# A change to a kernel

A Trainium2 kernel in Tile. Each change is traced through the code before it is run; then its result is given, and at the end why.

## The inputs

From the reference program:

~~~python
D_MODEL = 2048
BATCH = 1
SEQ = 256
DEPTH = 1
CHUNK = 64
QUERY_BLOCK = 128
SB_HEADS = 8
SB_HEAD_DIM = 128
MLA_HEADS = 8
MLA_NOPE_DIM = 128
MLA_ROPE_DIM = 64
MLA_V_DIM = 128
MLA_Q_RANK = 768
MLA_KV_RANK = 512
N_BRANCHES = 2
D_FF = -(-8 * D_MODEL // (3 * 256)) * 256
ROPE_THETA = 10000.0
NORM_EPS = 1e-6
NEG_INF = -1e30
SB_WIDTH = SB_HEADS * SB_HEAD_DIM
MLA_QK_DIM = MLA_NOPE_DIM + MLA_ROPE_DIM
IN_WIDTHS = [SB_WIDTH, SB_WIDTH, SB_WIDTH, MLA_Q_RANK, MLA_KV_RANK, MLA_ROPE_DIM, N_BRANCHES * D_MODEL]
D_IN = int(sum(IN_WIDTHS))
IN_OFFSETS = [int(o) for o in np.cumsum(IN_WIDTHS)[:-1]]
DA_HEADS = 4
DA_HD = 64
DA_W = DA_HEADS * 2 * DA_HD
SW_HEADS = 8
SW_KV = 2
SW_HD = 64
WINDOW = 128
SW_QW = SW_HEADS * SW_HD
SW_KW = SW_KV * SW_HD
MB_HEADS = 8
MB_HD = 64
MB_W = MB_HEADS * MB_HD
MB_BLOCK = 256
MB_TOPK = 3
MB_CHUNK = 32
Q_BLOCK = 128
N_BUCKETS = 32
MAX_DIST = 128
N_ATT_HEADS = DA_HEADS + SW_HEADS + MB_HEADS
N_BRANCH = 3
D_FF_2 = 5632
CONV_W = 3
def setup_inputs(seed=0):
    out = dict(first_inputs(seed))
    for name, value in second_inputs(seed + 1).items():
        if name != "x":
            out[name + "_2"] = value
    return out
def setup_inputs(seed=0):
    import zlib
    import numpy as np
    out = dict(_drawn_inputs(seed))
    spreads = {}
    factors = {'lam_q1_2': 153.881,
     'lam_k1_2': 2.769,
     'diff_subln_g_2': 18.718,
     'sinks_2': 44.238,
     'pre_mix_g_2': 3.103,
     'post_mix_g_2': 5.252,
     'pre_ffn_g_2': 4.31,
     'post_ffn_g_2': 68.028,
     'conv_b_2': 4.388,
     'lam_q2_2': 8.0,
     'lam_k2_2': 7.381}
    for name, (base, spread) in spreads.items():
        noise = np.random.default_rng([zlib.crc32(name.encode()), seed]).standard_normal(out[name].shape)
        drawn = base * np.exp(spread * noise) if base else spread * noise
        out[name] = __import__('jax').numpy.asarray(drawn.astype(out[name].dtype))
    for name, factor in factors.items():
        out[name] = (out[name] * factor).astype(out[name].dtype)
    return out
~~~

## The kernel

This version passes the check below. Parts that the changes do not touch are left out, as marked.

~~~python
import math
from contextlib import ExitStack
import numpy as np
import concourse.bass as bass
import concourse.bacc as bacc
import concourse.tile as tile
from concourse import mybir
from concourse.bass_utils import run_bass_kernel_spmd
F32 = mybir.dt.float32
F32R = mybir.dt.float32r
BF16 = mybir.dt.bfloat16
I32 = mybir.dt.int32
AF = mybir.ActivationFunctionType
OP = mybir.AluOpType
PSUM = bass.MemoryType.PSUM
P = 128
T = 256
NT = T // P
D = 2048
KD = D // P
FF = 5632
KF = FF // P
EPS = 1e-6
BIG = 1e30
LAM_INIT = 0.8 - 0.6 * math.exp(-0.3 * 0)
MAGIC = 1.5 * 2.0**23
def _two_pi():
    parts, rest = [], 2 * math.pi
    for i in range(4):
        step = 2.0 ** (-9 - 12 * i)
        c = math.floor(rest / step) * step
        parts.append(c)
        rest -= c
    return parts
TWO_PI = _two_pi()
G_BUFS = 64
PIECE = 1024
LOOK_DMA = 7
LOOK_SPLIT = 3
class Groups:
    def __init__(self):
        self.names, self.arrays, self.sizes = {}, {}, {}
    def add(self, key, w, col_groups):
        flat, where, off = [], [], 0
        k = w.shape[0] // P
        w3 = w.reshape(k, P, w.shape[1])
        for cols in col_groups:
            width = sum(b - a for a, b in cols)
            offs = []
            pk = PIECE // width
            for k0 in range(0, k, pk):
                kn = min(pk, k - k0)
                part = np.concatenate([w3[k0 : k0 + kn, :, a:b] for a, b in cols], axis=2)
                flat.append(np.ascontiguousarray(part.transpose(1, 0, 2)).reshape(-1))
                offs.append((off, k0, kn))
                off += P * kn * width
            where.append((width, offs))
        self.arrays["w_" + key] = np.concatenate(flat)
        self.sizes[key] = where
def heads(a, n, step, width, off=0):
    return [(a + i * step + off, a + i * step + off + width) for i in range(n)]
def span(a, n, w=512):
    return [[(a + i * w, a + (i + 1) * w)] for i in range(n)]
def column(v):
    return np.ascontiguousarray(v.reshape(-1, P).T)
def lay_out(x):
    g = Groups()
    w1 = x["w_in"][0]
    g.add(
        "in1",
        w1,
        [[(3072, 3584)], [(3584, 3840), (4352, 4416)], [(3840, 4352)]]
        + span(2048, 2) + span(0, 4, 256) + span(1024, 4, 256) + span(4416, 16, 256),
    )
    uq = [heads(384 * i, 2, 192, 128) for i in range(4)] + [heads(0, 8, 192, 64, 128)]
    g.add("uq", x["w_uq"][0], uq)
    ukv = [heads(h * 256, 2, 256, 128) for h in (0, 2, 4, 6)] + [heads(h * 256, 4, 256, 128, 128) for h in (0, 4)]
    g.add("ukv", x["w_ukv"][0], ukv)
    g.add("osb", x["w_o_sb"][0], span(0, 8, 256))
    g.add("omla", x["w_o_mla"][0], span(0, 8, 256))
    g.add("out1", x["w_out"][0], span(0, 4))
    both = [[(i * P, i * P + P), (FF + i * P, FF + i * P + P)] for i in range(KF)]
    g.add("gu", x["w_gate_up"][0], both)
    g.add("dn1", x["w_down"][0], span(0, 4))
    w2 = x["w_in_2"][0]
    swq = [[(1536 + h * 64, 1536 + h * 64 + 64) for i in ii for h in (i, 4 + i)] for ii in ((0, 1), (2, 3))]
    g.add(
        "in2",
        w2,
        span(0, 4, 256) + span(1024, 1) + swq + [[(2048, 2304)]]
        + span(2304, 4, 256) + span(3328, 1) + span(3840, 24, 256),
# ... lines 92 to 120 left out
    )
    a["lams"] = np.ascontiguousarray(
        np.concatenate([x["lam_q1_2"][0], x["lam_k1_2"][0], x["lam_q2_2"][0], x["lam_k2_2"][0], x["sinks_2"][0]])
    ).reshape(1, -1)
# ... lines 125 to 129 left out
def consts(a):
# ... lines 131 to 139 left out
    a["c_freq"] = np.tile(inv_freq(half)[None, :], (P, 1))
# ... lines 141 to 148 left out
def inv_freq(half):
    bits = FREQ_BITS
    assert len(bits) == half
    return np.array(bits, np.uint32).view(np.float32)
FREQ_BITS = [
# ... lines 154 to 158 left out
BUCKET_EDGES = [
# ... lines 160 to 162 left out
def rel_bucket(d):
    return np.searchsorted(np.array(BUCKET_EDGES), d, side="right") - 1
class Group:
    def __init__(self, key, idx, act, evac, kind="w", pre=None, hook=None, after=None):
        self.key, self.idx, self.act, self.evac = key, idx, act, evac
        self.kind, self.pre, self.hook, self.after = kind, pre, hook, after
        self.twin = self.of = self.ps = self.started = None
class Net:
    def __init__(self, ctx, tc, dram, sizes, colpos, out):
        self.tc, self.nc = tc, tc.nc
        self.dram, self.sizes, self.colpos, self.out = dram, sizes, colpos, out
        pool = lambda name, bufs, **k: ctx.enter_context(tc.tile_pool(name=name, bufs=bufs, **k))
# ... lines 175 to 177 left out
        self.mpool = pool("m", 4)
        self.gpool = pool("g", G_BUFS)
        self.pm = pool("pm", 4, space=PSUM)
        self.pa = pool("pa", 4, space=PSUM)
# ... lines 182 to 186 left out
    def name(self, s):
        self.n += 1
        return f"{s}_{self.n}"
    def g(self, s="g", dt=F32, shape=(P, 512)):
        return self.gpool.tile(list(shape), dt, tag="g", name=self.name(s))
    def pair(self, s):
        t = self.g(s, F32R)
        return t[:, 0:T], t[:, T : 2 * T], t
    def aux(self, s="aux"):
        return self.pa.tile([P, 512], F32, tag="aux", name=self.name(s))
    def small(self, w=2, s="st"):
        t = self.spool.tile([P, 16], F32, tag="st", name=self.name(s))
        return t[:, 0:w]
    def const(self, shape, s, dt=F32):
        return self.cpool.tile(list(shape), dt, name=s)
    def col(self, name, i):
        c = self.colpos[name] + i
        return self.colv[:, c : c + 1]
    def add_side(self, gens):
        self.queue.extend(gens)
    def step(self, width=2):
        while len(self.active) < width and self.queue:
            self.active.append(self.queue.pop(0))
        if self.active:
            gen = self.active.pop(0)
            try:
                next(gen)
                self.active.append(gen)
            except StopIteration:
                pass
    def drain_side(self):
        self.flush_tail()
        while self.active or self.queue:
            self.step()
    def add_tail(self, gen, after=None):
        self.tail.append((gen, after))
    def tail_step(self):
        old, self.tail = self.tail, []
        for gen, after in old:
            try:
                next(gen)
                self.tail.append((gen, after))
            except StopIteration:
                if after:
                    after()
    def flush_tail(self):
        while self.tail:
            self.tail_step()
    def load_piece(self, i):
# ... lines 236 to 244 left out
        raw = self.wpool.tile([P, PIECE], F32, tag="raw", name=self.name("raw"))
# ... lines 246 to 248 left out
    def load_x(self, j):
        for t in range(NT):
            c = slice(j * 512, (j + 1) * 512)
            self.nc.sync.dma_start(self.res[:, t, c], self.dram["x_nat"][:, t, c])
    def split_piece(self, i):
        raw, n, kn, width = self.raws.pop(i)
        hi = self.wpool.tile([P, PIECE], F32R, tag="hi", name=self.name("hi"))
        lo = self.wpool.tile([P, PIECE], F32R, tag="lo", name=self.name("lo"))
        self.nc.scalar.copy(hi[:, :n], raw[:, :n])
        self.nc.vector.tensor_tensor(lo[:, :n], raw[:, :n], hi[:, :n].bitcast(F32), op=OP.subtract)
        self.wts[i] = tuple(t[:, :n].rearrange("p (k c) -> p k c", k=kn) for t in (hi, lo)) + (width,)
    def load_ahead(self, i):
        while self.dma_at < min(len(self.order), i + LOOK_DMA + 1):
            self.load_piece(self.dma_at)
            self.dma_at += 1
    def split_ahead(self, i):
        while self.split_at < min(len(self.order), i + LOOK_SPLIT + 1):
            self.split_piece(self.split_at)
            self.split_at += 1
    def pieces(self, g):
        return len(self.sizes[g.key][g.idx][1])
    def run(self, groups):
# ... lines 271 to 280 left out
        slot = 0
        for i, (g, kp) in enumerate(self.order):
            self.load_ahead(i)
            if kp == 0:
                if g.pre:
                    g.pre()
                g.ps = [self.pm.tile([P, 512], F32, tag="mm", name=self.name("mm")) for _ in range(2)]
# ... lines 288 to 294 left out
                slot += 1
            if last:
                gen = g.evac(g.ps)
                if gen is not None:
                    self.add_tail(gen, g.after)
                elif g.after:
                    g.after()
            self.tail_step()
            self.step()
    def hook_of(self, g):
        return g.hook or (g.of.hook if g.of else None)
    def multiply(self, g, kp, wt, last):
        hi, lo, width = wt
        kn, ps = hi.shape[1], g.ps
        k0 = self.sizes[g.key][g.idx][1][kp][1]
        for kk in range(kn):
            xh, xl, both = g.act(k0 + kk)
            end = last and kk == kn - 1
            jobs = []
            nw = {"w": width // P, "a": 0, "m": 1}[g.kind]
            for n in range(nw):
                cs = slice(n * P, (n + 1) * P)
                jobs.append((n * 512, 2 * T, hi[:, kk, cs], both, False))
                jobs.append((n * 512 + T, T, lo[:, kk, cs], xh, end))
            cn = width - nw * P
            if cn:
                for t in range(NT):
                    ts = slice(t * P, (t + 1) * P)
                    o = t * 512 if g.kind == "a" else 512 + t * cn
                    for w, x in ((hi, xh), (lo, xh), (hi, xl)):
                        jobs.append((o, cn, x[:, ts], w[:, kk, nw * P :], end and x is xl))
            for o, on, lhs, rhs, stop in jobs:
                start = o // 512 not in g.started
                g.started.add(o // 512)
                self.nc.tensor.matmul(
                    ps[o // 512][:, o % 512 : o % 512 + on], lhsT=lhs, rhs=rhs, start=start, stop=stop, skip_group_check=True
                )
class Blocks(Net):
    def setup(self):
        nc, d = self.nc, self.dram
        self.cmat = self.const([P, 768], "cmat")
        self.colv = self.const([P, d["colv"].shape[1]], "colv")
        self.ident = self.cmat[:, 0:128]
        self.low = self.cmat[:, 128:256]
        self.neg1 = self.cmat[:, 256:384]
        self.mla_mask = self.cmat[:, 512:768]
        self.ident_bf = self.const([P, P], "ident_bf", BF16)
        self.strict_bf = self.const([P, P], "strict_bf", BF16)
        self.mhalf = self.const([P, 2], "mhalf")
        self.ones = self.const([P, 1], "ones")
        self.res = self.const([P, NT, D], "res")
        self.rbc = self.const([P, T], "rbc")
        self.rbq = self.const([P, T], "rbq")
        self.sums = self.const([P, NT, 4], "sums")
        self.pos = self.const([P, NT], "pos", I32)
        self.lams = self.const([P, 264], "lams")
        self.freq = self.g("freq")[:, 0:32]
        nc.scalar.preload_act_table_set("trig_and_small")
        nc.sync.dma_start(self.ident, d["c_mat"][:, 0:128])
        nc.scalar.dma_start(self.colv[:, 0:KD], d["colv"][:, 0:KD])
        nc.gpsimd.dma_start(self.pos, d["pos"])
        nc.gpsimd.dma_start(self.freq, d["c_freq"])
        nc.gpsimd.dma_start(self.lams, d["lams"][0:1, :].partition_broadcast(P))
        nc.vector.memset(self.mhalf, -0.5)
        nc.vector.memset(self.ones, 1.0)
    def cast_masks(self):
        self.nc.vector.tensor_copy(self.ident_bf, self.ident)
        self.nc.vector.tensor_copy(self.strict_bf, self.cmat[:, 384:512])
    def rstd(self, ss, n, w=NT):
        y, r = self.small(w), self.small(w, "r")
        self.nc.vector.tensor_scalar(y, ss, 1.0 / n, EPS, op0=OP.mult, op1=OP.add)
        self.nc.gpsimd.tensor_tensor(r, y, self.mhalf[:, 0:w], op=OP.pow)
        return r
    def sum_sq(self, src, acc):
        junk = self.g("junk")
        self.nc.scalar.activation(junk[:, 0 : src.shape[-1]], src, AF.Square, accum_out=acc)
    def stats(self, j):
        for t in range(NT):
            self.sum_sq(self.res[:, t, j * 512 : (j + 1) * 512], self.sums[:, t, j : j + 1])
    def total(self, n):
        ss = self.small()
        self.nc.vector.tensor_reduce(ss, self.sums, axis=mybir.AxisListType.X, op=OP.add)
        return self.rstd(ss, n)
    def diagonal(self, r):
        diag = self.mpool.tile([P, T], F32, tag="m", name=self.name("dg"))
        for t in range(NT):
            self.nc.vector.tensor_scalar(
                diag[:, t * P : (t + 1) * P], self.ident, r[:, t : t + 1], -1.0, op0=OP.mult, op1=OP.mult
            )
        return diag
    def broadcast_r(self, diag, qscale):
        nc = self.nc
        ps = self.aux("rb")
        nc.tensor.matmul(ps[:, 0:T], lhsT=self.neg1, rhs=diag, start=True, stop=True)
        nc.scalar.copy(self.rbc, ps[:, 0:T])
        if qscale is not None:
            nc.vector.tensor_scalar(self.rbq, ps[:, 0:T], qscale, None, op0=OP.mult)
    def split_act(self, dst, src, scale=None):
        nc = self.nc
        hi, lo = dst[0:2]
        if scale is None:
            nc.scalar.copy(hi, src)
            nc.vector.tensor_tensor(lo, src, hi.bitcast(F32), op=OP.subtract)
        else:
            nc.scalar.activation(hi, src, AF.Copy, scale=scale)
            nc.vector.scalar_tensor_tensor(lo, src, scale, hi.bitcast(F32), op0=OP.mult, op1=OP.subtract)
    def normed_tile(self, k, gname):
        ps = self.aux("tr")
        for t in range(NT):
            self.nc.tensor.transpose(ps[:, t * P : (t + 1) * P], self.res[:, t, k * P : (k + 1) * P], self.ident)
        u = self.pair("u")
        self.split_act(u, ps[:, 0:T], self.col(gname, k))
        return u
    def load_rows(self, i):
        self.gain = [self.g("gain") for _ in range(4)]
        for j in range(4):
            src = self.dram["rows"][i : i + 1, j * 512 : (j + 1) * 512].partition_broadcast(P)
            self.nc.gpsimd.dma_start(self.gain[j], src)
    def post_evac(self, j):
        def f(ps):
            tiles = [self.g("mg") for _ in range(NT)]
            for t in range(NT):
                self.sum_sq(ps[t], self.sums[:, t, j : j + 1])
                v = 1 - t
                self.nc.vector.tensor_tensor(tiles[v], ps[v], self.gain[j], op=OP.mult)
            self.gain[j] = None
            self.mg[j] = tiles
        return f
    def residual(self, j, r, t, half=None, dve=True):
        h = self.res[:, t, j * 512 : (j + 1) * 512]
        m = self.mg[j][t]
        if half is not None:
            h, m = (x[:, half * 256 : half * 256 + 256] for x in (h, m))
        if dve:
            self.nc.vector.scalar_tensor_tensor(h, m, r[:, t : t + 1], h, op0=OP.mult, op1=OP.add)
        else:
            self.nc.scalar.activation(m, m, AF.Copy, scale=r[:, t : t + 1])
            self.nc.gpsimd.tensor_tensor(h, h, m, op=OP.add)
    def renorm(self, first, gname, qscale, update=True, twin=None):
        self.u = [None] * KD
        if twin:
            first.twin, twin.of = twin, first
        units = {0: 1, 1: 2, 3: 3} if twin else {0: 1, 2: 2, 4: 3}
        sums = {1: 0, 3: 1, 4: 2, 5: 3}
        def unit(q):
            if update and q == 0:
                for half in range(2):
                    for t in range(NT):
                        self.residual(q, self.rpost, t, half)
            for k in range(4 * q, 4 * q + 4):
                self.u[k] = self.normed_tile(k, gname)
        def pre():
            self.r_ready = False
            if update:
                self.rpost = self.total(D)
            unit(0)
            ready(1)
        def ready(q):
            if update and q < 4:
                self.residual(q, self.rpost, 1, dve=False)
                self.residual(q, self.rpost, 0)
        def late():
            for q in range(4):
                self.stats(q)
                yield
            self.rpre = self.total(D)
            yield from broadcast()
        def broadcast():
            diag = self.diagonal(self.rpre)
            yield
            self.broadcast_r(diag, qscale)
            self.r_ready = True
        def hook(p):
            if p in units:
                unit(units[p])
                ready(units[p] + 1)
            if p == 5 and twin:
                self.add_tail(late())
            if not twin:
                if p in sums:
                    self.stats(sums[p])
                if p == 6:
                    self.rpre = self.total(D)
                if p == 7:
                    self.add_tail(broadcast())
        first.pre, first.hook = pre, hook
    def put_o(self, ps, name, scale=None):
        o = self.pair(name)
        self.split_act(o, ps[:, 0:T], scale)
        return o
    def stick_head(self, h):
        nc = self.nc
        q, k = self.sq[h], self.sk[h]
        v = [self.sv[h // 4][t][:, (h % 4) * P : (h % 4) * P + P] for t in range(NT)]
        z = self.aux("z")
        nc.tensor.matmul(z[:, 0:T], lhsT=k[:, 0:P], rhs=q, start=True, stop=False, skip_group_check=True)
        nc.tensor.matmul(z[:, T:384], lhsT=k[:, P:T], rhs=q[:, P:T], start=False, stop=False, skip_group_check=True)
        for c in (0, T):
            nc.tensor.matmul(z[:, c : c + P], lhsT=self.ident_bf, rhs=self.strict_bf, start=False, stop=False, skip_group_check=True)
        zz = z[:, 0:384]
        a = self.g("a")[:, 0:384]
        nc.scalar.activation(a, zz, AF.Abs)
        nc.scalar.activation(a, a, AF.Exp, scale=-1.0)
        nc.scalar.activation(a, a, AF.Ln, bias=self.ones)
        sp = self.g("sp")[:, 0:384]
        nc.vector.scalar_tensor_tensor(sp, zz, 0.0, a, op0=OP.max, op1=OP.add)
        yield
        nc.tensor.matmul(zz, lhsT=self.low, rhs=sp, start=False, stop=False, skip_group_check=True)
        nc.tensor.matmul(z[:, P:T], lhsT=self.neg1, rhs=sp[:, T:384], start=False, stop=True, skip_group_check=True)
        w = self.g("w")[:, 0:384]
        nc.scalar.activation(w, zz, AF.Exp)
        yield
        self.o_sb[h] = self.put_o(self.weigh(v, w), "osb")
    def weigh(self, v, w, ps=None, rows=slice(0, P)):
        nc = self.nc
        ps = self.aux("o") if ps is None else ps
        nc.tensor.matmul(ps[rows, 0:T], lhsT=v[0], rhs=w[:, 0:T], start=True, stop=False, skip_group_check=True)
        nc.tensor.matmul(ps[rows, P:T], lhsT=v[1], rhs=w[:, T:384], start=False, stop=True, skip_group_check=True)
        return ps
    def scores(self, parts, mask, floor=None):
        nc = self.nc
        s = self.aux("s")
        for c, w, qs, start in ((0, T, slice(P, T), True), (T, P, slice(0, P), False)):
            for i, (q, k) in enumerate(parts):
                nc.tensor.matmul(
                    s[:, c : c + w], lhsT=q[:, qs], rhs=k[:, 0:w], start=start and i == 0,
                    stop=i == len(parts) - 1, skip_group_check=True,
                )
        e = self.g("e")
        mn = self.small()
        for i, (c, w) in enumerate(((0, T), (T, P))):
# ... lines 526 to 528 left out
            )
        if floor is not None:
            nc.vector.tensor_scalar(mn, mn, floor, None, op0=OP.min)
        sm = self.small()
# ... lines 533 to 537 left out
    def divide(self, e, c):
        for i, (a, w) in enumerate(((0, T), (T, P))):
            self.nc.vector.tensor_scalar(e[:, a : a + w], e[:, a : a + w], c[:, i : i + 1], None, op0=OP.mult)
    def turn(self, e):
        nc = self.nc
        ps = self.aux("pt")
        for dst, src in ((0, 2), (1, 0), (2, 1)):
            nc.tensor.transpose(ps[:, dst * P : (dst + 1) * P], e[:, src * P : (src + 1) * P], self.ident)
        pt = self.g("pt")[:, 0:384]
        nc.vector.tensor_copy(pt, ps[:, 0:384])
        return pt
    def inverse(self, sm):
        c = self.small()
        self.nc.vector.reciprocal(c, sm)
        return c
    def mla_head(self, h):
        b = slice(64 * (h % 2), 64 * (h % 2) + 64)
        parts = [(self.mq[h], self.mk[h]), (self.mqr[h // 2][b], self.kr[b])]
        e, _, sm = self.scores(parts, self.mla_mask)
        self.divide(e, self.inverse(sm))
        yield
        w = self.turn(e)
        yield
        v = [self.mv[h // 4][t][:, (h % 4) * P : (h % 4) * P + P] for t in range(NT)]
        self.o_mla[h] = self.put_o(self.weigh(v, w), "omla")
    def bias_tile(self, h):
        m = self.mpool.tile([P, T], F32, tag="m", name=self.name("m"))
        src = bass.AP(self.bias.tensor, self.bias.offset + h * P * 384 + 127, [[383, P], [1, T]])
        self.nc.gpsimd.dma_start(m, src)
        return m
    def diff_head(self, h):
# ... lines 569 to 589 left out
        v = [self.dv[t][:, h * P : (h + 1) * P] for t in range(NT)]
        ps = self.aux("on")
        for j, (lhs, val, start) in enumerate(((w[:, 0:P], v[0], True), (w[:, P:T], v[0], False), (w[:, T:384], v[1], False))):
            c = P * min(j, 1)
            nc.tensor.matmul(ps[:, c : c + P], lhsT=lhs, rhs=val, start=start, stop=j != 1, skip_group_check=True)
        ss = self.small()
        for t in range(NT):
            self.sum_sq(ps[:, t * P : (t + 1) * P], ss[:, t : t + 1])
        r = self.rstd(ss, P)
        on = self.g("on")
        for t in range(NT):
            nc.vector.tensor_scalar(on[:, t * P : (t + 1) * P], ps[:, t * P : (t + 1) * P], r[:, t : t + 1], None, op0=OP.mult)
        yield
        po = self.aux("ot")
        for t in range(NT):
            nc.tensor.transpose(po[:, t * P : (t + 1) * P], on[:, t * P : (t + 1) * P], self.ident)
        self.o_a[h] = self.put_o(po, "oa", self.subg)
    def soft_pair(self, qs, ks, masks, vs, out, i, name, floors=None, sinks=None):
# ... lines 608 to 622 left out
        for j in range(2):
            ws.append(self.turn(es[j]))
            yield
        ps = self.aux("o")
        for j in range(2):
            self.weigh(vs[j], ws[j], ps, slice(64 * j, 64 * j + 64))
        out[i] = self.put_o(ps, name)
    def evac_rows(self, store, i, scale=None):
        def f(ps):
            tiles = []
            for t in range(NT):
                o = self.g("nat")
                if scale is None:
                    self.nc.scalar.copy(o, ps[t])
                else:
                    self.nc.scalar.activation(o, ps[t], AF.Copy, scale=self.rpre[:, t : t + 1])
                tiles.append(o)
            store[i] = tiles
        return f
    def gather(self, ps, name, scale=None, n=2):
        nc = self.nc
        low, o = self.g("low"), self.g(name)
        for i in range(n):
            c = slice(i * T, (i + 1) * T)
            a, b = ps[i][:, 0:T], ps[i][:, T : 2 * T]
            if scale is None:
                nc.scalar.copy(low[:, c], b)
                nc.vector.tensor_tensor(o[:, c], a, low[:, c], op=OP.add)
            else:
                nc.scalar.mul(low[:, c], b, scale)
                nc.vector.scalar_tensor_tensor(o[:, c], a, scale, low[:, c], op0=OP.mult, op1=OP.add)
        return o
    def scale_r(self, o, rb, n=2):
        o3 = o[:, 0 : n * T].rearrange("p (n t) -> p n t", n=n)
        self.nc.gpsimd.tensor_tensor(o3, o3, rb[:, None, :].to_broadcast([P, n, T]), op=OP.mult)
    def gathered(self, ps, name, rb, n=2):
        o = self.gather(ps, name, n=n)
        yield
        while not self.r_ready:
            yield
        self.scale_r(o, rb, n)
        return o
    def evac_cols(self, store, i, mult):
        def f(ps):
            if mult is None or isinstance(mult, float):
                o = self.gather(ps, "tr", mult)
            else:
                o = yield from self.gathered(ps, "tr", mult)
            for n in range(2):
                store[2 * i + n] = o[:, n * T : (n + 1) * T]
            store["pair", i] = o
        return f
    def rope_tables(self):
        nc = self.nc
        posf = self.const([P, NT], "posf")
        for _ in range(10):
            yield
        nc.vector.tensor_copy(posf, self.pos)
        self.cast_masks()
        self.trig = self.const([P, 2, NT * 32], "trig")
        r, n, nh = (self.g("rp")[:, 0 : NT * 32] for _ in range(3))
        for t in range(NT):
            nc.vector.tensor_scalar(r[:, t * 32 : (t + 1) * 32], self.freq, posf[:, t : t + 1], None, op0=OP.mult)
        def rounded(dst, src, scale):
            nc.vector.tensor_scalar(dst, src, scale, MAGIC, op0=OP.mult, op1=OP.add)
            nc.vector.tensor_scalar(dst, dst, MAGIC, None, op0=OP.subtract)
        def take(m, c):
            nc.vector.scalar_tensor_tensor(r, m, -c, r, op0=OP.mult, op1=OP.add)
        rounded(n, r, 1.0 / (2 * math.pi))
        rounded(nh, n, 1.0 / 2048)
        nc.vector.scalar_tensor_tensor(n, nh, -2048.0, n, op0=OP.mult, op1=OP.add)
        for c in TWO_PI:
            take(nh, 2048.0 * c)
            take(n, c)
        rounded(n, r, 1.0 / (2 * math.pi))
        for c in TWO_PI[:3]:
            take(n, c)
        lim = 3.1415925
        nc.vector.tensor_scalar(r, r, -lim, lim, op0=OP.max, op1=OP.min)
        a = self.g("rp")[:, 0 : NT * 32]
        half = self.const([P, 1], "halfpi")
        nc.vector.memset(half, math.pi / 2)
        nc.scalar.activation(self.trig[:, 0], r, AF.Sin)
        nc.scalar.activation(a, r, AF.Abs)
        nc.scalar.activation(self.trig[:, 1], a, AF.Sin, bias=half, scale=-1.0)
    def rotate(self, dst, src, t, n):
        nc = self.nc
        a, b = (self.g("ro")[:, 0 : n * 64].rearrange("p (h x j) -> p h x j", h=n, x=2) for _ in range(2))
        for o, which in ((a, 1), (b, 0)):
            f = self.trig[:, which, t * 32 : (t + 1) * 32][:, None, None, :].to_broadcast([P, n, 2, 32])
            nc.vector.tensor_tensor(o, src, f, op=OP.mult)
        nc.vector.tensor_tensor(dst[:, :, 0], a[:, :, 0], b[:, :, 1], op=OP.subtract)
        nc.vector.tensor_tensor(dst[:, :, 1], a[:, :, 1], b[:, :, 0], op=OP.add)
    def latents(self):
        nc = self.nc
        qa, qb, kv = self.lat["qa"], self.lat["qb"], self.lat["kv"]
        ss = self.small(2 * NT + NT)
        for t in range(NT):
            self.sum_sq(qa[t], ss[:, t : t + 1])
            self.sum_sq(qb[t][:, 0:256], ss[:, NT + t : NT + t + 1])
            self.sum_sq(kv[t], ss[:, 2 * NT + t : 2 * NT + t + 1])
        nc.vector.tensor_tensor(ss[:, 0:NT], ss[:, 0:NT], ss[:, NT : 2 * NT], op=OP.add)
        rq, rk = self.rstd(ss[:, 0:NT], 768), self.rstd(ss[:, 2 * NT :], 512)
        kr = self.g("kr")
        for t in range(NT):
            for src, r in ((qa[t], rq), (qb[t][:, 0:256], rq), (kv[t], rk)):
                nc.vector.tensor_scalar(src, src, r[:, t : t + 1], None, op0=OP.mult)
            for c in range(2):
                dst = kr[:, t * P + 64 * c : t * P + 64 * c + 64].rearrange("p (h x j) -> p h x j", h=1, x=2)
                self.rotate(dst, qb[t][:, 256:320].rearrange("p (h x j) -> p h x j", h=1, x=2), t, 1)
        for _ in range(4):
            yield
        cols = [(qa, c, "qn", c) for c in range(4)] + [(qb, c, "qn", 4 + c) for c in range(2)]
        cols += [(kv, c, "kvn", c) for c in range(4)]
        self.ql, self.kl = [], []
        for i, (src, c, gname, k) in enumerate(cols):
            ps = self.aux("lt")
            for t in range(NT):
                nc.tensor.transpose(ps[:, t * P : (t + 1) * P], src[t][:, c * P : (c + 1) * P], self.ident)
            u = self.pair("lat")
            self.split_act(u, ps[:, 0:T], self.col(gname, k))
            (self.ql if gname == "qn" else self.kl).append(u)
            if i % 2:
                yield
        ps = self.aux("lt")
        for t in range(NT):
            nc.tensor.transpose(ps[:, t * P : (t + 1) * P], kr[:, t * P : (t + 1) * P], self.ident)
        self.kr = self.const([P, T], "krt")
        nc.scalar.copy(self.kr, ps[:, 0:T])
    def evac_qb(self, ps):
        tiles = []
        for t in range(NT):
            o = self.g("qb")
            self.nc.scalar.activation(o[:, 0:320], ps[t][:, 0:320], AF.Copy, scale=self.rpre[:, t : t + 1])
            tiles.append(o)
        self.lat["qb"] = tiles
    def evac_qrope(self, ps):
        self.qrot = []
        for t in range(NT):
            o = self.g("qrot")
            form = lambda x: x.rearrange("p (h x j) -> p h x j", h=8, x=2)
            self.rotate(form(o), form(ps[t]), t, 8)
            self.qrot.append(o)
    def turn_qrope(self):
        for i in range(4):
            if i % 2 == 0:
                o = self.g("qrt")
                ps = self.aux("qt")
            c = (i % 2) * T
            for t in range(NT):
                self.nc.tensor.transpose(ps[:, c + t * P : c + (t + 1) * P], self.qrot[t][:, i * P : (i + 1) * P], self.ident)
            self.mqr[i] = o[:, c : c + T]
            if i % 2:
                self.nc.scalar.mul(o, ps, -(192.0 ** -0.5))
                yield
    def split_pair(self, src, store, i):
        hi, lo = self.g("hh", F32R), self.g("hl", F32R)
        self.split_act((hi, lo), src)
        for n in range(2):
            c = slice(n * T, (n + 1) * T)
            store[2 * i + n] = (hi[:, c], lo[:, c], None)
    def sigmoids(self, gates, bname, n):
        for p in range(n):
            while ("pair", p) not in gates:
                yield
            for i in (2 * p, 2 * p + 1):
                self.nc.scalar.activation(gates[i], gates[i], AF.Sigmoid, bias=self.col(bname, i))
            if p % 2:
                yield
    def branch_evac(self, b, j, nb, gates):
        nc = self.nc
        def evac(ps):
# ... lines 795 to 797 left out
            yield
            nc.gpsimd.tensor_tensor(g, g, y, op=OP.mult)
            if not b:
                return
            yield
            nc.gpsimd.tensor_tensor(g, g, gates["pair", p - 8], op=OP.add)
            if b < nb - 1:
                return
# ... lines 806 to 808 left out
    def swiglu_evac(self, i):
        nc = self.nc
        def f(ps):
            o = yield from self.gathered(ps, "gu", self.rbc)
            yield
            g, u = o[:, 0:T], o[:, T : 2 * T]
            nc.scalar.activation(g, g, AF.Silu)
            yield
            nc.gpsimd.tensor_tensor(g, g, u, op=OP.mult)
            yield
            self.h[i] = self.pair("h")
            self.split_act(self.h[i], g)
        return f
    def conv_evac(self, i):
        nc = self.nc
        def f(ps):
# ... lines 825 to 838 left out
            nc.scalar.activation(g, g, AF.Gelu_apprx_tanh)
            yield
            nc.gpsimd.tensor_tensor(g, g, v, op=OP.mult)
            yield
            self.h[i] = self.pair("h")
            self.split_act(self.h[i], g)
        return f
    def ffn(self, key_up, key_dn, evac, gname, row):
        self.h = [None] * KF
        ups = [Group(key_up, i, lambda k: self.u[k], evac(i)) for i in range(KF)]
        self.renorm(ups[0], gname, None, twin=ups[1])
        dns = [Group(key_dn, j, lambda k: self.h[k], self.post_evac(j), "a") for j in range(4)]
        dns[0].pre = lambda: self.load_rows(row)
        return ups + dns
    def mix_out(self, branches, gates, key_out, row):
        self.mix = [None] * KD
        gs = []
        for j in range(8):
            for b, (key, o) in enumerate(branches):
                gs.append(Group(key, j, lambda k, o=o: o[k], self.branch_evac(b, j, len(branches), gates)))
        outs = [Group(key_out, j, lambda k: self.mix[k], self.post_evac(j), "a") for j in range(4)]
        outs[0].pre = lambda: self.load_rows(row)
        return gs, outs
    def block1(self):
        nc = self.nc
        u = lambda k: self.u[k]
        self.lat, self.sv, self.mv = {}, {}, {}
        self.sq, self.sk, self.mq, self.mk, self.mqr = {}, {}, {}, {}, {}
        gates = {}
        self.o_sb, self.o_mla = [None] * 8, [None] * 8
        gs = [
            Group("in1", 0, u, self.evac_rows(self.lat, "qa", 1), "a"),
            Group("in1", 1, u, self.evac_qb, "a"),
            Group("in1", 2, u, self.evac_rows(self.lat, "kv", 1), "a", after=lambda: self.add_side([self.latents()])),
        ]
        self.renorm(gs[0], "pre1", P ** -0.5, update=False)
        gs += [Group("in1", 3 + i, u, self.evac_rows(self.sv, i, 1), "a") for i in range(2)]
        gs += [Group("in1", 5 + i, u, self.evac_cols(self.sq, i, self.rbq)) for i in range(4)]
        gs += [Group("in1", 9 + i, u, self.evac_cols(self.sk, i, self.rbc)) for i in range(4)]
        def stick():
            self.drain_side()
            nc.scalar.preload_act_table_set("natural_log_exp_and_others")
            self.add_side([self.stick_head(h) for h in range(8)])
        ql, kl = (lambda k: self.ql[k]), (lambda k: self.kl[k])
        gs += [Group("uq", i, ql, self.evac_cols(self.mq, i, -(192.0 ** -0.5))) for i in range(4)]
        gs[-4].pre = stick
        gs += [Group("uq", 4, ql, self.evac_qrope, "a", after=lambda: self.add_side([self.turn_qrope()]))]
        gs += [Group("ukv", i, kl, self.evac_cols(self.mk, i, None)) for i in range(4)]
        gs += [Group("ukv", 4 + i, kl, self.evac_rows(self.mv, i), "a") for i in range(2)]
        heads = [self.mla_head(h) for h in range(8)]
        gs[-1].after = lambda: self.add_side(heads + [self.sigmoids(gates, "bg1", 16)])
        gs += [Group("in1", 13 + i, u, self.evac_cols(gates, i, self.rbc)) for i in range(16)]
        mixes, outs = self.mix_out([("osb", self.o_sb), ("omla", self.o_mla)], gates, "out1", 0)
        mixes[0].pre = self.drain_side
        ffn = self.ffn("gu", "dn1", self.swiglu_evac, "ffn1", 1)
        ffn[1].after = lambda: self.add_side([self.bias_rows()])
        return gs + mixes + outs + ffn
    def bias_rows(self):
        nc, d = self.nc, self.dram
        tab, hot, mask = self.g("tab"), self.g("hot"), self.g("bm")
        nc.gpsimd.dma_start(tab[:, 0:P], d["tab"])
        nc.gpsimd.dma_start(hot[:, 0:384], d["c_hot"])
        nc.gpsimd.dma_start(mask[:, 0:384], d["c_bmask"])
        yield
        yield
        ps = self.aux("bias")
        nc.tensor.matmul(ps[:, 0:384], lhsT=tab[:, 0:P], rhs=hot[:, 0:384], start=True, stop=True)
        nc.vector.tensor_tensor(mask[:, 0:384], ps[:, 0:384], mask[:, 0:384], op=OP.add)
        self.bias = self.tc.dram_tile([20, P, 384], F32, name="bias")
        nc.gpsimd.dma_start(self.bias, mask[0:20, None, 0:384].to_broadcast([20, P, 384]))
    def scalars(self):
        nc = self.nc
        lams = self.lams
        s = self.const([P, 4], "lam")
        junk = self.g("junk")
        for i in range(2):
            nc.vector.scalar_tensor_tensor(
                junk[:, 0:64], lams[:, i * 128 : i * 128 + 64], 1.0, lams[:, i * 128 + 64 : i * 128 + 128],
                op0=OP.mult, op1=OP.mult, accum_out=s[:, i : i + 1],
            )
        nc.scalar.activation(s[:, 0:2], s[:, 0:2], AF.Exp)
        nc.vector.tensor_tensor(s[:, 2:3], s[:, 1:2], s[:, 0:1], op=OP.subtract)
        nc.vector.tensor_scalar(s[:, 2:3], s[:, 2:3], LAM_INIT, None, op0=OP.subtract)
        nc.vector.tensor_scalar(s[:, 3:4], self.col("sub", 0), 1.0 - LAM_INIT, None, op0=OP.mult)
        self.nlam, self.subg = s[:, 2:3], s[:, 3:4]
        self.sinks = self.const([P, 2, 8], "sinks")
        nc.vector.tensor_copy(self.sinks[:, 0], lams[:, 256:264])
        nc.vector.tensor_scalar(self.sinks[:, 1], lams[:, 256:264], -1.0, None, op0=OP.mult)
    def evac_sw(self, ps):
        o = self.g("sv")
        for t in range(NT):
            self.nc.scalar.activation(
                o[:, t * P : (t + 1) * P], ps[1][:, t * P : (t + 1) * P], AF.Copy, scale=self.rpre[:, t : t + 1]
            )
        self.swv = [o[:, t * P : (t + 1) * P] for t in range(NT)]
        k = yield from self.gathered(ps, "sk", self.rbc, n=1)
        self.swk = k[:, 0:T]
    def block2(self):
        nc = self.nc
        u = lambda k: self.u[k]
        dq, dk, dv, bq, bk, bv, sq = {}, {}, {}, {}, {}, {}, {}
        self.o_a, self.o_b, self.o_c = [None] * 4, [None] * 4, [None] * 4
        gates = {}
        def diffs():
            self.dq, self.dk, self.dv = dq, dk, dv[0]
            self.scalars()
            self.add_side([self.diff_head(h) for h in range(4)])
        def windows():
            gens = []
            for i in range(4):
                vs = [[self.swv[t][:, 64 * j : 64 * j + 64] for t in range(NT)] for j in range(2)]
                hs = (i, 4 + i)
                gens.append(
                    self.soft_pair(
                        sq[i], self.swk, [4 + h for h in hs], vs, self.o_b, i, "ob",
                        floors=[self.sinks[:, 1, h : h + 1] for h in hs], sinks=[self.sinks[:, 0, h : h + 1] for h in hs],
                    )
                )
            self.add_side(gens)
        def mobas():
            gens = []
            for i in range(4):
                hs = (2 * i, 2 * i + 1)
                vs = [[bv[0][t][:, 64 * h : 64 * h + 64] for t in range(NT)] for h in hs]
                gens.append(self.soft_pair(bq[i], bk[i], [12 + h for h in hs], vs, self.o_c, i, "oc"))
            self.add_side(gens + [self.sigmoids(gates, "bg2", 24)])
        gs = [
            Group("in2", 0, u, self.evac_cols(dq, 0, self.rbq)),
            Group("in2", 1, u, self.evac_cols(dq, 1, self.rbq)),
            Group("in2", 2, u, self.evac_cols(dk, 0, self.rbc)),
            Group("in2", 3, u, self.evac_cols(dk, 1, self.rbc)),
            Group("in2", 4, u, self.evac_rows(dv, 0, 1), "a", after=diffs),
            Group("in2", 5, u, self.evac_cols(sq, 0, self.rbq)),
            Group("in2", 6, u, self.evac_cols(sq, 1, self.rbq)),
            Group("in2", 7, u, self.evac_sw, "m", after=windows),
            Group("in2", 8, u, self.evac_cols(bq, 0, self.rbq)),
            Group("in2", 9, u, self.evac_cols(bq, 1, self.rbq)),
            Group("in2", 10, u, self.evac_cols(bk, 0, self.rbc)),
            Group("in2", 11, u, self.evac_cols(bk, 1, self.rbc)),
            Group("in2", 12, u, self.evac_rows(bv, 0, 1), "a", after=mobas),
        ]
        self.renorm(gs[0], "pre2", -0.125, twin=gs[1])
        gs += [Group("in2", 13 + i, u, self.evac_cols(gates, i, self.rbc)) for i in range(24)]
        mixes, outs = self.mix_out([("oa", self.o_a), ("ob", self.o_b), ("oc", self.o_c)], gates, "out2", 2)
        mixes[0].pre = self.drain_side
        return gs + mixes + outs + self.ffn("up", "dn2", self.conv_evac, "ffn2", 3)
    def finish(self):
        r = self.total(D)
        for j in range(4):
            for t in range(NT):
                self.residual(j, r, t, dve=t == 0 or j == 3)
                c = slice(j * 512, (j + 1) * 512)
                self.nc.sync.dma_start(self.out[t * P : (t + 1) * P, c], self.res[:, t, c])
    def build(self):
        self.setup()
        self.add_side([self.rope_tables()])
        groups = self.block1() + self.block2()
        groups[-1].after = self.finish
        self.run(groups)
def kernel(**inputs):
    arrays, sizes, colpos = lay_out({k: np.asarray(v) for k, v in inputs.items()})
    nc = bacc.Bacc("TRN2", target_bir_lowering=False, num_devices=1)
    dram = {
        n: nc.dram_tensor(n, a.shape, mybir.dt.from_np(a.dtype), kind="ExternalInput").ap() for n, a in arrays.items()
    }
    out = nc.dram_tensor("out", (T, D), F32, kind="ExternalOutput").ap()
    with tile.TileContext(nc) as tc, ExitStack() as ctx:
        ctx.enter_context(tc.manual_schedule())
        Blocks(ctx, tc, dram, sizes, colpos, out).build()
    r = run_bass_kernel_spmd(nc, [arrays], core_ids=[0])
    return r.results[0]["out"].reshape(1, T, D)
~~~

## The check

Each version is built for the chip and then run in the instruction-level simulator with its race detector on. The run must end, and the outputs must be finite and agree with the reference within bounds. A version can fail by a data race, a semaphore race, a deadlock, NaN or inf, wrong values, a read of memory that it has not written, or a refusal by the build. The simulator fills memory that was never written with NaN and refuses most reads of bytes that still belong to an earlier tile. Tile gives a tile its slot at its first write; tiles of one tag take their slots in the order in which the code first writes them, while other ready work may be reordered; a deadlock over slots is found when the kernel is built.

## Change 1, to the kernel above

~~~diff
--- before.py
+++ after.py
@@ -33,7 +33,7 @@
         rest -= c
     return parts
 TWO_PI = _two_pi()
-G_BUFS = 64
+G_BUFS = 58
 PIECE = 1024
 LOOK_DMA = 7
 LOOK_SPLIT = 3
@@ -347,19 +347,25 @@
         self.rbq = self.const([P, T], "rbq")
         self.sums = self.const([P, NT, 4], "sums")
         self.pos = self.const([P, NT], "pos", I32)
-        self.lams = self.const([P, 264], "lams")
         self.freq = self.g("freq")[:, 0:32]
         nc.scalar.preload_act_table_set("trig_and_small")
         nc.sync.dma_start(self.ident, d["c_mat"][:, 0:128])
         nc.scalar.dma_start(self.colv[:, 0:KD], d["colv"][:, 0:KD])
         nc.gpsimd.dma_start(self.pos, d["pos"])
         nc.gpsimd.dma_start(self.freq, d["c_freq"])
-        nc.gpsimd.dma_start(self.lams, d["lams"][0:1, :].partition_broadcast(P))
         nc.vector.memset(self.mhalf, -0.5)
         nc.vector.memset(self.ones, 1.0)
+        self.idle = self.const([P, P], "idle", BF16)
+        nc.vector.memset(self.idle, 0.0)
+        self.warm(8)
     def cast_masks(self):
         self.nc.vector.tensor_copy(self.ident_bf, self.ident)
         self.nc.vector.tensor_copy(self.strict_bf, self.cmat[:, 384:512])
+    def warm(self, n):
+        ps = self.aux("warm")
+        rhs = self.idle[:, None, :].to_broadcast([P, 4, P])
+        for _ in range(n):
+            self.nc.tensor.matmul(ps.rearrange("p (a b) -> p a b", a=4), lhsT=self.idle, rhs=rhs, start=True, stop=True)
     def rstd(self, ss, n, w=NT):
         y, r = self.small(w), self.small(w, "r")
         self.nc.vector.tensor_scalar(y, ss, 1.0 / n, EPS, op0=OP.mult, op1=OP.add)
@@ -446,8 +452,11 @@
         def pre():
             self.r_ready = False
             if update:
+                self.warm(12)
                 self.rpost = self.total(D)
             unit(0)
+            if not update:
+                self.warm(4)
             ready(1)
         def ready(q):
             if update and q < 4:
@@ -688,12 +697,16 @@
             nc.vector.tensor_scalar(dst, dst, MAGIC, None, op0=OP.subtract)
         def take(m, c):
             nc.vector.scalar_tensor_tensor(r, m, -c, r, op0=OP.mult, op1=OP.add)
+        yield
         rounded(n, r, 1.0 / (2 * math.pi))
         rounded(nh, n, 1.0 / 2048)
         nc.vector.scalar_tensor_tensor(n, nh, -2048.0, n, op0=OP.mult, op1=OP.add)
         for c in TWO_PI:
             take(nh, 2048.0 * c)
             take(n, c)
+            if c == TWO_PI[1]:
+                yield
+        yield
         rounded(n, r, 1.0 / (2 * math.pi))
         for c in TWO_PI[:3]:
             take(n, c)
@@ -720,17 +733,21 @@
         for t in range(NT):
             self.sum_sq(qa[t], ss[:, t : t + 1])
             self.sum_sq(qb[t][:, 0:256], ss[:, NT + t : NT + t + 1])
+        yield
+        for t in range(NT):
             self.sum_sq(kv[t], ss[:, 2 * NT + t : 2 * NT + t + 1])
         nc.vector.tensor_tensor(ss[:, 0:NT], ss[:, 0:NT], ss[:, NT : 2 * NT], op=OP.add)
         rq, rk = self.rstd(ss[:, 0:NT], 768), self.rstd(ss[:, 2 * NT :], 512)
         kr = self.g("kr")
         for t in range(NT):
+            yield
             for src, r in ((qa[t], rq), (qb[t][:, 0:256], rq), (kv[t], rk)):
                 nc.vector.tensor_scalar(src, src, r[:, t : t + 1], None, op0=OP.mult)
+            yield
             for c in range(2):
                 dst = kr[:, t * P + 64 * c : t * P + 64 * c + 64].rearrange("p (h x j) -> p h x j", h=1, x=2)
                 self.rotate(dst, qb[t][:, 256:320].rearrange("p (h x j) -> p h x j", h=1, x=2), t, 1)
-        for _ in range(4):
+        for _ in range(2):
             yield
         cols = [(qa, c, "qn", c) for c in range(4)] + [(qb, c, "qn", 4 + c) for c in range(2)]
         cols += [(kv, c, "kvn", c) for c in range(4)]
@@ -891,11 +908,13 @@
         mixes, outs = self.mix_out([("osb", self.o_sb), ("omla", self.o_mla)], gates, "out1", 0)
         mixes[0].pre = self.drain_side
         ffn = self.ffn("gu", "dn1", self.swiglu_evac, "ffn1", 1)
-        ffn[1].after = lambda: self.add_side([self.bias_rows()])
+        ffn[-2].after = lambda: self.add_side([self.bias_rows()])
         return gs + mixes + outs + ffn
     def bias_rows(self):
         nc, d = self.nc, self.dram
         tab, hot, mask = self.g("tab"), self.g("hot"), self.g("bm")
+        self.lams = self.g("lams")[:, 0:264]
+        nc.gpsimd.dma_start(self.lams, d["lams"][0:1, :].partition_broadcast(P))
         nc.gpsimd.dma_start(tab[:, 0:P], d["tab"])
         nc.gpsimd.dma_start(hot[:, 0:384], d["c_hot"])
         nc.gpsimd.dma_start(mask[:, 0:384], d["c_bmask"])
~~~

### Trace

1. Hunks in order.
 - `G_BUFS` 64 to 58: slots of pool tag "g", each `[P, 512]` fp32.
 - `setup`: the const `lams` and its DMA go. A bf16 const `idle` `[P, P]` is added with a memset, plus `self.warm(8)`.
 - `warm(n)`: one "aux" PSUM tile and n matmuls of `idle` into it.
 - `renorm.pre`: `warm(12)` before `total` when updating, `warm(4)` after `unit(0)` otherwise.
 - `rope_tables`: three more yields.
 - `latents`: yields between statistics, scaling and rotation; the later wait drops from 4 to 2.
 - `block1`: `bias_rows` moves from `ffn[1].after` to `ffn[-2].after`.
 - `bias_rows`: `lams` becomes a "g" tile loaded there.

2. Is `warm` legal? `idle` is written by `memset` on VectorE before the first matmul, and Tile draws that dependency. `lhsT` is bf16 `[128, 128]`. `rhs` is `idle[:, None, :].to_broadcast([P, 4, P])`, 512 moving columns with partitions in dim 0. The output is 4 x 128 = 512 fp32, or 2048 bytes, exactly one bank. The Trainium skill's PSUM page gives one bank as the limit of a matmul output. All operands are finite (0 x 0), so no NaN arises.

3. Can the warm matmuls spoil accumulation bits? Each has `start=True`, which by the PSUM page clears bits only in the written bank and quadrants. The aux tile owns its bank. Whoever gets that bank next begins with its own start or with a transpose: `stick_head` starts z with `start=True`, and `weigh` starts likewise. Nobody reads the warm tile, and its release follows its last matmul. This closes.

4. Is `trig` still written before `rotate`? in1 group 0 has width 512, so pk = 2 and there are 8 pieces. Group 1 has width 320, so pk = 3 and there are 6 pieces. Group 2 has 8. `latents` is added at the end of group 2, 22 pieces in. `rope_tables` gets one `step` per piece: calls 1 to 10 are the initial yields, and 11, 12 and 13 end at the new ones. Call 14 writes `trig`. 14 < 22, so the order is kept.

5. Do the yields in `latents` leave `ss`, `rq` or `rk` stale? `ss[:, 0:NT]` is combined after all three `sum_sq` sets. Scaling of both t values is emitted before the transposes. There are now 1 + 4 + 2 + 5 = 12 yields against 9, and `stick` calls `drain_side` before `uq` reads `self.ql`. Complete before use.

6. Who writes `lams` before `scalars` reads it? `ffn[-2]` is the down group j = 2 of block 1. Down group 3 follows with 22 pieces (44 / 2), and `bias_rows` needs three calls. Its first call issues the DMA into `self.lams`. `scalars` runs in block 2 after in2 group 4, and `bias_tile` later still. The source row is 4 x 64 + 8 = 264 wide, matching the slice. Written under that name in time.

7. "g" slots around `bias_rows`: 44 `h` tiles, 6 `mg`, 1 remaining gain, plus tab, hot, mask and lams = 55. Later in j = 3, with the three helpers released, the count is at most 44 + 6 + 1 + 1 + 2 `mg` + junk = 55. Both fit 58.

8. Do 58 slots carry the up projection of the first FFN? `self.u` holds 16 tiles: `normed_tile` makes one `pair` per k, and `pair` takes one "g" tile for hi and lo. Every up group reads all of them through `lambda k: self.u[k]`, up to group 43. `self.h[i] = self.pair("h")` adds one tile per group, and each is kept until the down groups. Each gu group is 256 wide, so pk = 4 and it has 4 pieces.

9. When is `h[i]` written relative to the groups? Number the pieces so that group i ends at 4i + 3 from group 1 on. There the evac generator's first call runs `gather`, which takes `low` and `o`. Call 2 does `scale_r`, call 3 Silu, call 4 the product, and call 5 takes `h[i]` at piece 4i + 7, the end of group i + 1. The older generator stands first in `self.tail`, so `h[i]` precedes `low` and `o` of group i + 1.
 - First: end of group 1 takes `h[0]`, then `low` and `o` of group 1: 16 + 1 + 2 = 19.
 - Middle, end of group 20: `h[0..19]` is 20 tiles, 16 + 20 + 2 = 38.
 - End of group 40: `h[0..39]` is 40, 16 + 40 + 2 = 58. This just fits.
 - End of group 41: `h[0..40]` is 41, 16 + 41 = 57. `low` takes the 58th slot, and `o` asks for a 59th.
 - End of group 42: the demand would be 16 + 42 + 2 = 60.
 The passing code's 64 covers that 60, so the count agrees with it.

10. Can something free a slot for `o` of group 41? `low` is read by the `tensor_tensor` that writes `o`, so it stays. `h[0..40]` is read only by the down groups. `o` of group 40 is already counted as released after the `h[40]` split. The 16 `u` tiles are released only after their last readers, the matmuls of group 43.

11. Could TensorE run ahead into group 43 and free `u[0]`? Each group takes two "mm" tiles from `pool("pm", 4, space=PSUM)`. Group 42 holds two and group 41 the other two. Group 43's first write needs a bank of group 41. Each of those is read by `nc.vector.tensor_tensor(o[:, c], a, low[:, c], op=OP.add)`, which waits for the slot of `o`. Hence `o` of group 41 waits on `u`, `u` on group 43, group 43 on a bank of group 41, and that bank on `o`. Reordering ready work cannot open this cycle. Tile's first-write order within the tag also bars a later tile from helping.

12. Do the hidden lines of `run` matter? Lines around `order` are partly left out. In this FFN the twin argument pairs only up groups 0 and 1, and the printed loop takes tiles, evac and `tail_step` as counted. The verdict does not need the hidden `conv_evac` lines, since block 1's FFN comes first.

13. Weighing: the warm matmuls, the yields and the moved `lams` each close. The smaller "g" pool meets a closed wait cycle at group 41 of the first FFN, on every schedule, and a slot deadlock is found at build time before any numeric result. The forecast is a deadlock over slots.

Verdict before the run: it deadlocks (chance of passing: 6 in 100).

### Result

The version deadlocked.

~~~text
DeadlockException: Deadlock detected!
Tile gu_1915_10323 (needed by I-10325, InstTensorTensor from kernel.py::659) is waiting for a slot of tag 'g' of pool 'g' (bufs=58); all of that tag's slots are held by h_1259_6391, h_1260_6394, h_1267_6443, h_1284_6545, h_1301_6647, h_1318_6749, h_1335_6851, h_1352_6953, h_1369_7055, h_1386_7157, h_1403_7259, h_1420_7361, h_1437_7463, h_1454_7565, h_1471_7667, h_1488_7769, h_1505_7871, h_1522_7973, h_1539_8075, h_1556_8177, h_1573_8279, h_1590_8381, h_1607_8483, h_1624_8585, h_1641_8687, h_1658_8789, h_1675_8891, h_1692_8993, h_1709_9095, h_1726_9197, h_1743_9299, h_1760_9401, h_1777_9503, h_ [cut]
Tile raw_1916_10328 (needed by I-10329, InstDMACopy from kernel.py::247) is waiting for a slot of tag 'raw' of pool 'w' (bufs=4); all of that tag's slots are held by raw_1899_10226, raw_1904_10251, raw_1907_10274, raw_1910_10297.
If the tiles on a line above must be live at the same time, raise bufs= for their tag or give some of them another tag.
  line 1024, in kernel: with tile.TileContext(nc) as tc, ExitStack() as ctx:
~~~

## Trying a fix

Steps 9 to 11 found this: gu_1915, needed by I-10325, is the `o` of `gather` in group 41, refused a 59th slot under bufs=58. The holder list is cut after `h_` tiles; raw_1916 waits downstream. One repair is to restore enough slots; 64 also covers hidden `conv_evac`.

~~~diff
--- before.py
+++ after.py
@@ -34,5 +34,5 @@
     return parts
 TWO_PI = _two_pi()
-G_BUFS = 58
+G_BUFS = 64
 PIECE = 1024
 LOOK_DMA = 7
~~~

The counted peak is 16 + 42 + 2 = 60, so 64 slots let `o` of groups 41 and 42 be written and group 43 release `u`. Space should fit: the passing version had 64 slots plus the 1056-byte `lams`, now replaced by a 256-byte `idle`. The new `lams` tile raises the down-group count to only 55. The remaining risk is an effect of the moved yields or of `lams` held into block 2, which looks small. Chance of passing: 93 in 100.

The patched version passed the check.

The run confirms that 64 slots remove the deadlock; the patched version was not run on a chip. It cures the fault for the check and gives up the smaller pool, one part of the change. Counts from 60 to 63 were not tried. That 64 "also covers hidden `conv_evac`" leaned on left-out lines; the pass bears it out. No run tested another hunk alone.

## Why change 1 failed

Tiles that must be live together need as many slots as there are tiles. The rule comes from the code's reads and from the message. Before the change, `G_BUFS = 64` covered the up projection's counted demand of 60, so group 43 could be reached and could release `u`. With 58 slots, the readers that would free a slot wait on the tile that lacks one.

On a chip. The build stops while the instructions are being ordered, so no program exists and nothing reaches a chip.

The trace in hindsight. The forecast was right, by the true cause. Steps 9 to 11 decided it: the 59th slot at group 41, and the cycle through `pm`. Step 9 is false at its first trip: "end of group 1 takes `h[0]`". `gathered` also loops on `while not self.r_ready`, and the adjacent names `h_1259` and `h_1260` point to `h[0]` and `h[1]` taken together, two pieces before `h_1267`, so no `h` is held at the end of group 1. The later trips are unaffected. Step 12 assumed the left-out part of `run`; the step of 17 in the message's `h` names fits four pieces of `raw`, `hi` and `lo`, two `mm` tiles, `low`, `o` and `h` per group (12 + 2 + 3). The patched version keeps `warm`, the new yields and the moved `lams`, so together these pass the simulator with 64 slots.

To carry over. When a pool's `bufs` is cut, count the tiles live together at the point where most of them are held, here `u`, `h`, `low` and `o` near the end of the up projection, and check whether the readers that would free a slot themselves wait on the tile that lacks one.
